# A change to a kernel

A Trainium2 kernel in raw Bass. Each change is traced through the code before it is run; then its result is given, and at the end why.

## The inputs

From the reference program:

~~~python
D_MODEL = 1024
BATCH = 1
SEQ = 512
DEPTH = 1
DEC_BATCH = 1
DEC_SEQ = 1024
PAST_LEN = 128
MIX_DIM = D_MODEL
POOL_WINDOWS = (2, 4, 8, 16)
N_POOL_GROUPS = len(POOL_WINDOWS)
POOL_DIM = MIX_DIM // 2
POOL_GROUP_DIM = POOL_DIM // N_POOL_GROUPS
N_HEADS = 8
QK_NOPE_DIM = 64
QK_ROPE_DIM = 32
V_HEAD_DIM = 64
ATTN_DIM = N_HEADS * V_HEAD_DIM
Q_LORA_RANK = 384
KV_LORA_RANK = 256
ROPE_THETA = 10000.0
Q_BLOCK = 128
IN_PROJ_DIM = POOL_DIM + Q_LORA_RANK + KV_LORA_RANK + QK_ROPE_DIM
N_EXPERTS = 16
CAPACITY_FACTOR = 2
FFN_HIDDEN = 512
LN_EPS = 1e-5
RMS_EPS = 1e-6
DEEPNORM_ALPHA = (2.0 * DEPTH) ** 0.25
DEEPNORM_BETA = (8.0 * DEPTH) ** -0.25
kernel_name = "hybrid_pool_mla_expert_choice_encoder"
_drawn_inputs = setup_inputs
def setup_inputs(seed: int = 0) -> dict:
    key = jax.random.key(seed)
    ks = jax.random.split(key, 24)
    f32 = jnp.float32
    L = DEPTH
    def nrm(k, shape, scale):
        return jax.random.normal(k, shape, f32) * scale
    return {
        "x_prompt": jax.random.normal(ks[0], (BATCH, SEQ, D_MODEL), f32),
        "x_sample": jax.random.normal(ks[1], (DEC_BATCH, DEC_SEQ, D_MODEL), f32),
        "ln_in_g": 1.0 + nrm(ks[2], (D_MODEL,), 0.02),
        "ln_in_b": nrm(ks[3], (D_MODEL,), 0.02),
        "w_in": nrm(ks[4], (L, D_MODEL, IN_PROJ_DIM), D_MODEL ** -0.5),
        "w_pool": nrm(ks[5], (L, N_POOL_GROUPS, POOL_GROUP_DIM, POOL_GROUP_DIM), POOL_GROUP_DIM ** -0.5),
        "pool_scale": 1.0 + nrm(ks[6], (L, POOL_DIM), 0.1),
        "q_norm_g": 1.0 + nrm(ks[7], (L, Q_LORA_RANK), 0.02),
        "w_uq": nrm(ks[8], (L, Q_LORA_RANK, N_HEADS * (QK_NOPE_DIM + QK_ROPE_DIM)), Q_LORA_RANK ** -0.5),
        "kv_norm_g": 1.0 + nrm(ks[9], (L, KV_LORA_RANK), 0.02),
        "w_ukv": nrm(ks[10], (L, KV_LORA_RANK, N_HEADS * (QK_NOPE_DIM + V_HEAD_DIM)), KV_LORA_RANK ** -0.5),
        "w_o": nrm(ks[11], (L, MIX_DIM, D_MODEL), MIX_DIM ** -0.5 * DEEPNORM_BETA),
        "ln1_g": 1.0 + nrm(ks[12], (L, D_MODEL), 0.02),
        "ln1_b": nrm(ks[13], (L, D_MODEL), 0.02),
        "w_router": nrm(ks[14], (L, D_MODEL, N_EXPERTS), D_MODEL ** -0.5),
        "w_gate": nrm(ks[15], (L, N_EXPERTS, D_MODEL, FFN_HIDDEN), D_MODEL ** -0.5),
        "w_up": nrm(ks[16], (L, N_EXPERTS, D_MODEL, FFN_HIDDEN), D_MODEL ** -0.5),
        "w_down": nrm(ks[17], (L, N_EXPERTS, FFN_HIDDEN, D_MODEL), FFN_HIDDEN ** -0.5 * DEEPNORM_BETA),
        "ln2_g": 1.0 + nrm(ks[18], (L, D_MODEL), 0.02),
        "ln2_b": nrm(ks[19], (L, D_MODEL), 0.02),
    }
def setup_inputs(seed=0):
    import zlib
    import numpy as np
    out = dict(_drawn_inputs(seed))
    spreads = {}
    factors = {'ln_in_b': 2.879,
     'q_norm_g': 8.0,
     'kv_norm_g': 8.0,
     'ln2_g': 24.351,
     'ln2_b': 23.88,
     'pool_scale': 4.472,
     'ln1_g': 2.677,
     'ln1_b': 3.73}
    for name, (base, spread) in spreads.items():
        noise = np.random.default_rng([zlib.crc32(name.encode()), seed]).standard_normal(out[name].shape)
        drawn = base * np.exp(spread * noise) if base else spread * noise
        out[name] = __import__('jax').numpy.asarray(drawn.astype(out[name].dtype))
    for name, factor in factors.items():
        out[name] = (out[name] * factor).astype(out[name].dtype)
    return out
~~~

## The kernel

This version passes the check below. Parts that the changes do not touch are left out, as marked.

~~~python
from contextlib import ExitStack
import concourse.bass as bass
from concourse import mybir
import numpy as np
F32, F32R, U32, I32 = mybir.dt.float32, mybir.dt.float32r, mybir.dt.uint32, mybir.dt.int32
ALU, ACT, AX = mybir.AluOpType, mybir.ActivationFunctionType, mybir.AxisListType
P = 128
D = 1024
S_SAMPLE, S_PROMPT = 1024, 512
T = S_SAMPLE + S_PROMPT
N_TILES = T // P
SAMPLE_TILES = S_SAMPLE // P
POOL_WINDOWS = (2, 4, 8, 16)
POOL_DIM, GROUP = 512, 128
N_HEADS, NOPE, ROPE, V_DIM = 8, 64, 32, 64
# ... lines 16 to 18 left out
N_EXPERTS, FFN = 16, 512
CAP_SAMPLE, CAP_PROMPT = 2 * S_SAMPLE // N_EXPERTS, 2 * S_PROMPT // N_EXPERTS
# ... lines 21 to 23 left out
KD = D // P
QT_, KVT_ = Q_RANK // P, KV_RANK // P
class Scope:
    def __init__(self, nc, ctx):
        self.nc, self.ctx, self.sems = nc, ctx, []
    def sb(self, name, shape, dt=F32):
        return self.ctx.enter_context(self.nc.sbuf_tensor(name, shape, dt))
    def ps(self, name, shape=(P, 512)):
        return self.ctx.enter_context(self.nc.psum_tensor(name, list(shape), F32))
    def sem(self, name):
        self.sems.append(self.ctx.enter_context(self.nc.semaphore(name)))
        return self.sems[-1]
# ... lines 36 to 38 left out
    for n, after in zip(numbers, numbers[1:] + [None]):
# ... lines 40 to 48 left out
def f32(ap):
    return ap.bitcast(F32)
def phase_project(nc, ident, dram, late, handed):
    with ExitStack() as ctx:
# ... lines 53 to 59 left out
        RING = Kept.RING
        w_raw = late.shared[:, :].rearrange("p (r c) -> p r c", r=RING)
        w_hi, w_lo = handed.w_hi, handed.w_lo
# ... lines 63 to 74 left out
        KR = 2 * ROPE
        q_g, kv_g = m.sb("q_norm_gain", [P, QT_]), m.sb("kv_norm_gain", [P, KVT_])
        qT, kvT = m.sb("qT", [P, QT_, 2 * P]), m.sb("kvT", [P, KVT_, 2 * P])
        qT_hi, qT_lo = m.sb("qT_hi", [P, QT_, 2 * P], F32R), m.sb("qT_lo", [P, QT_, 2 * P], F32R)
        kvT_hi, kvT_lo = m.sb("kvT_hi", [P, KVT_, 2 * P], F32R), m.sb("kvT_lo", [P, KVT_, 2 * P], F32R)
        krT_hi, krT_lo = m.sb("krT_hi", [KR, 2 * P], F32R), m.sb("krT_lo", [KR, 2 * P], F32R)
        uT, u_stored = late.uT, late.u_stored
        ps_tr = [m.ps(f"ps_transpose{b}") for b in range(2)]
        ps_lat = [m.ps(f"ps_lat{b}") for b in range(2)]
        ps_u = [m.ps(f"ps_u{b}") for b in range(2)]
        ps_qr, ps_kv = m.ps("ps_latT_q_rope"), m.ps("ps_latT_kv")
        x_loaded = [m.sem(f"a_x_loaded{s}") for s in range(2)]
        consts_loaded, ln_loaded = m.sem("a_consts_loaded"), m.sem("a_ln_loaded")
        ln_g_loaded = m.sem("a_ln_g_loaded")
        w_loaded = [m.sem(f"a_w_loaded{s}") for s in range(RING)]
        w_hi_done, w_lo_done = m.sem("a_w_hi_done"), m.sem("a_w_lo_done")
# ... lines 91 to 104 left out
        filled = m.sem("a_filled")
        N_BLOCKS = N_TILES // 2
        PAIRS = N_BLOCKS // 2
# ... lines 108 to 111 left out
        late.done_with = [x.num for x in m.sems]
        block = ctx.enter_context(nc.Block())
        @block.sync
        def _(sp):
# ... lines 116 to 118 left out
            def load_w(c):
                if c >= RING:
                    sp.wait_ge(w_lo_done, c - RING + 1)
                if c < KD:
                    sp.dma_start(w_raw[:, c % RING, :], dram["w_in"][c * P:(c + 1) * P, :]).then_inc(w_loaded[c % RING], 16)
                else:
                    dst = w_raw[:, c % RING, 0:512].rearrange("p (h v) -> p h v", v=V_DIM)
                    sp.dma_start(dst, w_ukv_v[c - KD][:, :, NOPE:]).then_inc(w_loaded[c % RING], 16)
# ... lines 127 to 315 left out
        def _(dve):
# ... lines 317 to 335 left out
            def rest_x0T(j, s, slot):
                for h in range(2):
                    dve.wait_ge(tr_hi_done, 2 * (2 * j + s) + h + 1)
                    hi = x0T_hi[slot][:, 4 * h:4 * h + 4, s * P:(s + 1) * P]
# ... lines 340 to 342 left out
            def scale_latents(j, s, position):
# ... lines 344 to 356 left out
                both = k_rope[:, s, 0:KR].rearrange("p (d c) -> p d c", d=2)
# ... lines 358 to 564 left out
def phase_attention(nc, ident, dram, late, handed):
    with ExitStack() as ctx:
        m = Scope(nc, ctx)
        BLK = 512
        PAIRS, BLOCKS, UNITS = N_HEADS // 2, 6, 12
        steps = [(b, [t]) if b % 3 < 2 else (b, [2 * t, 2 * t + 1])
                 for b in range(BLOCKS) for t in range(4 if b % 3 < 2 else 2)]
        STEPS, HALVES = len(steps), 2 * len(steps)
        first_step = [[b for b, _ in steps].index(b) for b in range(BLOCKS)]
# ... lines 574 to 588 left out
        latent_hi, latent_lo = handed.w_hi, handed.w_lo
        k_hi, k_lo = m.sb("k_hi", [P, 2, T], F32R), m.sb("k_lo", [P, 2, T], F32R)
        q_hi, q_lo = handed.rounded_queries(latent_hi), handed.rounded_queries(latent_lo)
        q_table, q_work = m.sb("q_table", [P, S_SAMPLE]), m.sb("q_work", [P, BLK])
# ... lines 593 to 602 left out
        u_in, sum_a, sum_b = (late.shared[:, x * W_MAX:(x + 1) * W_MAX] for x in range(3))
        counted = late.shared[:, 3 * W_MAX:4 * W_MAX]
        inv_count = counted[:, PAD:PAD + S_SAMPLE]
        PIECE = 260
        ps_s = [m.ps(f"ps_scores{s}", (P, 1024)) for s in range(2)]
        ps_t = [m.ps(f"ps_probsT{s}") for s in range(2)]
        ps_k = [ps_s[0][:, 0:BLK], ps_s[0][:, BLK:2 * BLK], ps_s[1][:, 0:BLK]]
        ps_q, ps_o = m.ps("ps_q"), m.ps("ps_o")
        ps_k_first = [None, None, ps_o[:, :]]
        FIRST_PROMPT_KEYS = 2
        IN_QUERY_BANK = (1, 5, 7, 9)
        BANK_FREE_AFTER = {2: 1, 3: 3, 4: 4, 5: 2, 6: 5, 7: 6, 8: 7, 9: 8, 10: 9}
        QUERY_FREE_AFTER = {2: 2, 4: 6, 5: 8}
        ps_unit = [(ps_q if u in IN_QUERY_BANK else ps_s[1][:, BLK:2 * BLK] if u == UNITS - 1 else ps_o)[:, 0:2 * P] for u in range(UNITS)]
# ... lines 617 to 622 left out
        wq_widened, w_hi_done, w_lo_done = handed.wq_widened, handed.w_hi_done, handed.w_lo_done
        k_done, k_hi_done, k_lo_done = m.sem("b_k_done"), m.sem("b_k_hi_done"), m.sem("b_k_lo_done")
# ... lines 625 to 627 left out
        t_done, t_hi_done, t_lo_done = m.sem("b_t_done"), m.sem("b_t_hi_done"), m.sem("b_t_lo_done")
# ... lines 629 to 634 left out
        used_by_project, late.done_with = late.done_with, [x.num for x in m.sems if x not in by_pool_queue]
# ... lines 636 to 640 left out
        def _(sp):
# ... lines 642 to 698 left out
            for s in range(2):
                sp.wait_ge(o_stored[s], 32 * PAIRS)
        @block.gpsimd
        def _(pool):
# ... lines 703 to 714 left out
            for start, n in ((0, S_SAMPLE), (S_SAMPLE, S_PROMPT)):
# ... lines 716 to 720 left out
                for g, window in enumerate(POOL_WINDOWS):
# ... lines 722 to 732 left out
                    while size < window:
                        src, dst, other = dst, other, dst
                        half = size // 2
                        lo, hi = reach + half, width - (reach - 1) - half
                        by_pieces(dst, src, src, lo, hi, ALU.add, left=half, right=half)
                        reach, size = lo, 2 * size
                    body = slice(PAD, PAD + n)
                    by_pieces(dst, dst, counted, PAD, PAD + n, ALU.mult)
                    by_pieces(dst, dst, u_in, PAD, PAD + n, ALU.subtract)
# ... lines 742 to 753 stand in the diff
                act.activation(handed.query_weights(latent_hi), handed.wq_as_rows(), ACT.Copy).then_inc(w_hi_done, 1)
            def round_q(i, b):
                act.wait_ge(q_rotated, BLOCKS * i + b + 1)
                if b != 0 or not isinstance(i, int) or i > 0:
                    act.wait_ge(s_done, STEPS * i + (first_step[b - 1] if b else first_step[-1] - STEPS))
                act.activation(q_hi[:, b % 2, :], q_work[:, :], ACT.Copy).then_inc(q_hi_done, 1)
            def round_probsT(i, n):
                unit = unit_of[n]
                for h in range(2):
                    act.wait_ge(o_done, UNITS * i + max(unit - 1, 0))
                    act.wait_ge(t_done, HALVES * i + 2 * n + h + 1)
                    act.activation(pT_hi[unit % 2][half_place(n, h)], ps_t[h][:, :].rearrange("p (k t) -> p k t", t=P),
                                   ACT.Copy).then_inc(t_hi_done, 1)
            def exponent(i, n):
                tiles = steps[n][1]
                act.wait_ge(t_done, HALVES * i + 2 * max(n - 1, 0))
# ... lines 770 to 778 left out
            def copy_low(i, unit):
                act.wait_ge(o_done, UNITS * i + unit + 1)
                act.wait_ge(o_added, UNITS * i + max(unit - 1, 0))
                act.activation(o_low[:, unit % 2, :], ps_unit[unit][V_DIM:P, :], ACT.Copy).then_inc(o_low_copied, 1)
            def round_keys(i, blocks=range(3), bank=ps_k):
                for blk in blocks:
                    act.wait_ge(k_done, 3 * i + blk + 1)
                    for head in range(2):
                        act.activation(k_hi[NOPE:P, head, blk * BLK:(blk + 1) * BLK],
                                       bank[blk][head * NOPE:(head + 1) * NOPE, :], ACT.Copy).then_inc(k_hi_done, 1)
            def step(i, first=False, last=False):
                for n in range(STEPS):
# ... lines 791 to 795 left out
                    in_block = n - first_step[steps[n][0]]
# ... lines 797 to 800 left out
                        round_q(*ahead)
                    if first and n == FIRST_PROMPT_KEYS:
# ... lines 803 to 808 stand in the diff
                round_probsT(i, STEPS - 1)
                if not last:
# ... lines 811 to 820 left out
            with act.Fori(1, PAIRS - 1) as i:
                step(i)
            step(PAIRS - 1, last=True)
        @block.vector
        def _(dve):
            def widen_weights(i):
                dve.wait_ge(wq_loaded, 16 * (i + 1))
                dve.wait_ge(w_lo_done, 3 * i)
                handed.widen_query_weights(nc)
            def rest_key_weights(i):
                dve.wait_ge(w_hi_done, 2 * i + 1)
                nc.vector.tensor_tensor(handed.key_weights(latent_lo), handed.wk_as_rows(), f32(handed.key_weights(latent_hi)),
                                        ALU.subtract).then_inc(w_lo_done, 1)
            def rest_query_weights(i, head):
                dve.wait_ge(w_hi_done, 2 * i + 2)
                nc.vector.tensor_tensor(handed.query_weights(latent_lo, head), handed.wq_wide[:, :, head, :],
                                        f32(handed.query_weights(latent_hi, head)), ALU.subtract).then_inc(w_lo_done, 1)
            def rotate(i, b):
# ... lines 839 to 844 left out
                nc.vector.tensor_tensor(q_work[:, :], ps_q[:, :], q_table[:, position:position + BLK], ALU.mult).then_inc(q_rotated, 1)
            def rest_q(i, b):
                dve.wait_ge(q_hi_done, BLOCKS * i + b + 1)
                nc.vector.tensor_tensor(q_lo[:, b % 2, :], q_work[:, :], f32(q_hi[:, b % 2, :]), ALU.subtract).then_inc(q_lo_done, 1)
# ... lines 849 to 928 left out
        def _(pe):
            def key_block(i, blk, bank=ps_k):
                if blk == 0:
                    pe.wait_ge(w_lo_done, 3 * i + 1)
                for k in range(KVT_):
                    w_hi, w_lo = (handed.key_weights(x)[:, k, :] for x in (latent_hi, latent_lo))
# ... lines 935 to 937 left out
            def query_block(i, b):
# ... lines 939 to 947 left out
                for k in range(QT_):
                    w_hi, w_lo = (handed.query_weights(x, head)[:, k, :] for x in (latent_hi, latent_lo))
# ... lines 950 to 975 left out
            def transpose_probs(i, n):
                for h in range(2):
                    pe.wait_ge(exp_done, 2 * STEPS * i + 2 * n + h + 1)
                    pe.wait_ge(t_lo_done, HALVES * i + max(2 * n + h - 1, 0))
                    for k in range(4):
                        last = nc.tensor.transpose(ps_t[h][:, k * P:(k + 1) * P],
                                                   probs[:, n % 2, (4 * h + k) * P:(4 * h + k + 1) * P], ident[:, :])
                    last.then_inc(t_done, 1)
            def outputs(i, unit, part=0, n=STEPS - 1, last_pair=False):
# ... lines 985 to 990 left out
                pe.wait_ge(t_lo_done, HALVES * i + 2 * last_step[unit] + 2)
# ... lines 992 to 995 left out
                for k in range(part * nk // parts, (part + 1) * nk // parts):
                    both = v_parts[:, start // P + k, head, :, :].rearrange("p a v -> p (a v)")
                    nc.tensor.matmul(ps_unit[unit], both, pT_hi[unit % 2][:, k, :], start=k == 0, stop=False)
# ... lines 999 to 1004 stand in the diff
                if blk == 0:
                    query_block(0, 0)
            def step(i, first=False, last=False):
                for n in range(STEPS):
# ... lines 1009 to 1015 left out
                    if ahead and n == (1 if first and n < first_step[1] else first_step[steps[n][0]]):
# ... lines 1017 to 1030 left out
                    last_half = nc.tensor.matmul(ps_q[inv_as_rows], row_sum[:, half, :, :].rearrange("p h t -> p (h t)"), ident[:, :],
                                                 start=half == 0, stop=half == 1)
                last_half.then_inc(sums_turned, 1)
# ... lines 1034 to 1039 stand in the diff
            step(PAIRS - 1, last=True)
class Kept:
    RING, SMALL = 5, 4160
    def __init__(self, m):
        self.uT, self.inv_row = m.sb("uT_then_o_out", [P, 4, 2 * P]), m.sb("inv_row", [2 * N_TILES, P])
        self.o_out = self.uT[0:V_DIM, :, :].rearrange("p (b g) t -> p b (g t)", b=2)
        self.u_stored = m.sem("u_stored")
# ... lines 1047 to 1061 stand in the diff
        self.wq_loaded, self.wk_loaded = m.sem("wq_loaded"), m.sem("wk_loaded")
        self.wq_widened, self.w_hi_done, self.w_lo_done = m.sem("wq_widened"), m.sem("w_hi_done"), m.sem("w_lo_done")
        self.kv_loaded, self.q_loaded = [m.sem(f"kv_loaded{x}") for x in range(3)], [m.sem(f"q_loaded{x}") for x in range(3)]
    POOL_COLS, LATENT_COLS, REST_COLS = slice(0, 512), slice(512, 1024), slice(1024, 1024 + P)
    def queries(self, w, blk):
        return w[:, 3:6, self.POOL_COLS] if blk == 2 else w[:, 0:3, self.POOL_COLS if blk else self.LATENT_COLS]
    def keys(self, part, blk):
        if blk == 0:
            return self.first_keys[:, part * 1024:(part + 1) * 1024].rearrange("p (k t) -> p k t", k=KVT_)
        w = (self.w_hi, self.w_lo)[part]
        return w[:, 6:8, self.POOL_COLS] if blk == 2 else w[:, 3:5, self.LATENT_COLS]
    def rounded_queries(self, w):
        return w[:, 5:7, self.LATENT_COLS]
    def key_weights(self, w):
        return w[:, 0:KVT_, self.REST_COLS]
    def query_weights(self, w, head=None):
        return w[:, KVT_:KD, self.REST_COLS] if head is None else w[:, KVT_ + head:KD:2, self.REST_COLS]
    def wk_as_rows(self):
        return self.wk_raw[:, :, :, :].rearrange("p t h c -> p t (h c)")
    def wq_as_rows(self):
        return self.wq_wide[:, :, :, :].rearrange("p t h c -> p (t h) c")
    def widen_query_weights(self, nc):
        half = ROPE // 2
        for dst, src, size in ((0, NOPE, ROPE), (ROPE, NOPE + half, half), (ROPE + half, NOPE, half), (2 * ROPE, 0, NOPE)):
            nc.vector.tensor_copy(self.wq_wide[:, :, :, dst:dst + size], self.wq_raw[:, :, :, src:src + size]).then_inc(self.wq_widened, 1)
    def load_keys(self, sp, dram, blk):
        cols = slice(blk * 512, (blk + 1) * 512)
        for x, part in enumerate(("hi", "lo")):
            sp.dma_start(f32(self.keys(x, blk)), dram["kvT_" + part].rearrange("(k p) t -> p k t", p=P)[:, :, cols]).then_inc(self.kv_loaded[blk], 16)
    def load_queries(self, sp, dram, blk):
        cols = slice(blk * 512, (blk + 1) * 512)
        for part, w in (("hi", self.w_hi), ("lo", self.w_lo)):
            sp.dma_start(f32(self.queries(w, blk)), dram["qT_" + part].rearrange("(k p) t -> p k t", p=P)[:, :, cols]).then_inc(self.q_loaded[blk], 16)
    def load_weights(self, nc, sp, dram, q_column, head):
        w_q = dram["w_uq"].rearrange("(t p) (h c) -> p t (h c)", p=P, c=QK)
        w_k = dram["w_ukv"].rearrange("(t p) (h c) -> t p h c", p=P, c=NOPE + V_DIM)
        sp.dma_start(self.wq_raw[:, :, :, :].rearrange("p t h c -> p t (h c)"),
                     w_q[:, :, bass.ds(q_column, 2 * QK)]).then_inc(self.wq_loaded, 16)
        for k in range(KVT_):
            sp.dma_start(self.wk_raw[:, k, :, :], w_k[k][:, bass.ds(head, 2), 0:NOPE]).then_inc(self.wk_loaded, 16)
class ExpertWeights:
    CHUNK, HALF, N_CHUNKS = 2048, FFN // 2, 6
    EARLY = 4
    GATE, UP, DOWN = (0, 2), (1, 3), (4, 5)
    def __init__(self, m, dram, late):
        self.dram = dram
# ... lines 1108 to 1114 stand in the diff
    def load(self, sp, e, c):
        if c in self.DOWN:
            rows = slice((c - 4) * 2 * P, (c - 3) * 2 * P)
            src = self.dram["w_down"][bass.ds(e, 1), rows, :].rearrange("e (k p) d -> p (e k) d", p=P)
            dst = self.raw[c].rearrange("p (k d) -> p k d", d=D)
# ... lines 1120 to 1125 left out
def phase_mix(nc, ident, dram, route, experts, late, first_rows):
    with ExitStack() as ctx:
        m = Scope(nc, ctx)
# ... lines 1129 to 1135 stand in the diff
        x0, x1, acc = m.sb("x0_again", [P, 2, D]), m.sb("x1", [P, 2, D]), m.sb("acc_out", [P, 2, D])
        ln_g, ln_b = m.sb("ln1_g_all", [P, D]), m.sb("ln1_b_all", [P, D])
# ... lines 1138 to 1151 left out
        value, index = m.sb("topk_value", [P, CAP_SAMPLE + CAP_PROMPT]), m.sb("topk_index", [P, CAP_SAMPLE + CAP_PROMPT], U32)
        lists = m.sb("topk_lists", [P, 2, P])
        turned_second = m.sb("topk_turned_second", [P, 2, 2, N_EXPERTS])
        first_wins, token_f = m.sb("topk_first_wins", [P, 2, N_EXPERTS]), m.sb("topk_token_f", [P, 2, N_EXPERTS])
# ... lines 1156 to 1167 stand in the diff
        pool_hi_done, pool_lo_done = m.sem("c_pool_hi_done"), m.sem("c_pool_lo_done")
        x0_loaded = [m.sem(f"c_x0_loaded{s}") for s in range(2)]
# ... lines 1170 to 1268 left out
        def _(pool):
# ... lines 1270 to 1272 left out
            pool.memset(affinity[:, :], 0.0).then_inc(filled, 1)
            pool.memset(left[(JOIN - 1) % 2][:, :], -1.0).then_inc(filled, 1)
            pool.memset(affT[:, :], -1.0).then_inc(filled, 1)
            pool.memset(lists[:, :, :], 0.0).then_inc(filled, 1)
            pool.memset(w_router[:, :, :], 0.0).then_inc(filled, 1)
            pool.wait_ge(filled, 7)
# ... lines 1279 to 1283 left out
            pool.wait_ge(ln_loaded, 48)
            def scale_attention(s, slot):
                pool.wait_ge(mix_loaded[slot], 16 * ((s - slot) // 2 + 1) if isinstance(s, int) else 8 * (s - slot) + 16)
                pool.wait_ge(inv_loaded[slot], 32 * ((s - slot) // 2 + 1) if isinstance(s, int) else 16 * (s - slot) + 32)
                pool.tensor_tensor(mix_raw[:, slot, :, :], mix_raw[:, slot, :, :], inv_rows[:, slot, :, :], ALU.mult).then_inc(mix_scaled, 1)
# ... lines 1289 to 1305 left out
            for c in range(experts.EARLY - 1):
                pool.wait_ge(experts.hi_done, c + 1)
                pool.tensor_tensor(experts.lo[c][:, :], experts.raw[c], f32(experts.hi[c][:, :]), ALU.subtract).then_inc(experts.lo_done, 1)
        @block.scalar
        def _(act):
            def round_attention(s, slot):
                act.wait_ge(mix_scaled, s + 1)
                if not isinstance(s, int) or s >= 2:
                    act.wait_ge(wo_done, s - 1)
                act.activation(mix_hi[:, slot, 4:8, :], mix_raw[:, slot, :, :], ACT.Copy).then_inc(mix_hi_done, 1)
# ... lines 1316 to 1327 stand in the diff
                if has(s, 2):
                    act.wait_ge(logits_done, s - 1)
                    act.activation(logitsT[:, :], ps_r[:, 0:P], ACT.Copy).then_inc(logits_copied, 1)
                if has(s, -1) and not (isinstance(s, int) and s + 1 >= N_TILES):
                    round_attention(s + 1, 1 - slot)
                    round_pool(s + 1, 1 - slot)
                if has(s, 1):
# ... lines 1335 to 1337 left out
                    act.activation(acc[:, 1 - slot, :], x1[:, 1 - slot, :], ACT.Copy, scale=ALPHA).then_inc(acc_done, 1)
# ... lines 1339 to 1342 left out
                if has(s, 1):
                    for h in range(2):
# ... lines 1345 to 1347 left out
                        act.activation(x1T[:, 4 * h:4 * h + 4, :], ps_t[h][:, :].rearrange("p (k t) -> p k t", t=P),
                                       ACT.Copy).then_inc(t_copied, 1)
            steps(act, step)
            act.wait_ge(wo_done, N_TILES)
            for c in range(experts.EARLY):
                act.wait_ge(experts.loaded[c], 16)
                act.activation(experts.hi[c][:, :], experts.raw[c], ACT.Copy).then_inc(experts.hi_done, 1)
            act.wait_ge(topk_step, LAST_VALUES)
            for part in range(4):
                to, got = list_of(part, value, 1)
                act.activation(to, got, ACT.Copy).then_inc(values_listed, 1)
        @block.vector
        def _(dve):
            def scale_attention(s, slot):
                dve.wait_ge(mix_loaded[slot], 16 * ((s - slot) // 2 + 1) if isinstance(s, int) else 8 * (s - slot) + 16)
                dve.wait_ge(inv_loaded[slot], 32 * ((s - slot) // 2 + 1) if isinstance(s, int) else 16 * (s - slot) + 32)
                nc.vector.tensor_tensor(mix_raw[:, slot, :, :], mix_raw[:, slot, :, :], inv_rows[:, slot, :, :], ALU.mult).then_inc(mix_scaled, 1)
            def rest_attention(s, slot):
                dve.wait_ge(mix_hi_done, s + 1)
                nc.vector.tensor_tensor(mix_lo[:, slot, 4:8, :], mix_raw[:, slot, :, :], f32(mix_hi[:, slot, 4:8, :]),
                                        ALU.subtract).then_inc(mix_lo_done, 1)
            def rest_pool(s, slot):
                dve.wait_ge(pool_hi_done, s + 1)
# ... lines 1371 to 1384 stand in the diff
            dve.wait_ge(ln_loaded, 48)
            dve.wait_ge(filled, 7)
            now, buffer, n_steps = affT, 0, 0
            def topk_round(r, rows, size, first=False, replace=(None, None)):
# ... lines 1389 to 1400 left out
                nc.vector.max_index(index[rows, 8 * r:8 * r + 8], eight, now[rows, 0:size]).then_inc(topk_step, 1)
# ... lines 1402 to 1411 left out
            def step(s, slot=None):
# ... lines 1413 to 1421 left out
                if has(s, 2):
# ... lines 1423 to 1426 left out
                    nc.vector.tensor_scalar(affinity[:, rows_of(s - 2)], e_logits[:, :], e_inv[:, :], None, ALU.mult).then_inc(r_aff_done, 1)
# ... lines 1428 to 1493 left out
            nc.vector.tensor_tensor(token_f[:, :, :], first(0), turned_second[:, 0, :, :], ALU.subtract).then_inc(merge_step, 1)
            dve.wait_ge(merge_step, 3)
            nc.vector.tensor_tensor(token_f[:, :, :], token_f[:, :, :], first_wins[:, :, :], ALU.mult).then_inc(merge_step, 1)
# ... lines 1497 to 1501 left out
            nc.vector.tensor_scalar(route["rows"][1], token_f[:, 1, :], 2.0, second_half[:, 0:1], ALU.mult, ALU.add).then_inc(lists_copied, 1)
        @block.tensor
        def _(pe):
            def pool_product(s, slot):
                pe.wait_ge(d_loaded[slot], 16 * ((s - slot) // 2 + 1) if isinstance(s, int) else 8 * (s - slot) + 16)
                for g in range(4):
                    last = nc.tensor.matmul(ps_t[0][:, g * P:(g + 1) * P], w_pool[:, g, :], d[slot][:, g, :], start=True, stop=True)
                last.then_inc(pool_done, 1)
            def output_slices(s, slot, order):
# ... lines 1511 to 1519 stand in the diff
                return last
            def step(s, slot=None):
# ... lines 1522 to 1529 stand in the diff
                    if not isinstance(s, int) or s >= 2:
                        pe.wait_ge(summed, s - 1)
                    output_slices(s, slot, range(0, 3))
# ... lines 1533 to 1541 left out
                if has(s, -1) and not (isinstance(s, int) and s + 1 >= N_TILES):
                    pool_product(s + 1, 1 - slot)
# ... lines 1544 to 1556 left out
                if isinstance(s, int) and s == 1:
                    pe.wait_ge(ln_loaded, 48)
# ... lines 1559 to 1580 left out
class ExpertRows:
    def __init__(self, m):
        self.sample, self.prompt = m.sb("x_rows_sample", [CAP_SAMPLE, D]), m.sb("x_rows_prompt_halves", [P, D // 2])
        self.into = (self.sample[:, :], self.prompt[:, :])
        self.gathered = [m.sem(f"rows_gathered{q}") for q in range(2)]
    def sources(self, dram):
        return dram["x1"], dram["x1"].rearrange("t (h c) -> (t h) c", h=2)
class OutputNorm:
    EARLY, FIX = 4, N_TILES
# ... lines 1590 to 1596 left out
    def __init__(self, nc, m, dram, experts, g_wide, b_wide, unused, unused_early, fixed):
        self.nc, self.dram = nc, dram
        self.rows = experts.rows + [fixed[:, :]]
        self.ln_g, self.ln_b = m.sb("ln2_g_all", [P, D]), m.sb("ln2_b_all", [P, D])
        self.g_wide, self.b_wide, self.unused, self.unused_early = g_wide, b_wide, unused, unused_early
        self.stats, self.moments = m.sb("ln2_stats", [P, 2, 2, 6]), m.sb("ln2_moments", [P, N_TILES + 1, 2])
        self.rstd, self.minus_mean = m.sb("ln2_rstd", [P, N_TILES + 1]), m.sb("ln2_minus_mean", [P, N_TILES + 1])
        self.half_neg, self.eps, self.carrier = m.sb("e_minus_half", [P, 2]), m.sb("e_eps", [P, 2]), m.sb("e_wait_carrier", [P, 1])
        again = range(self.EARLY, self.EARLY + experts.N_CHUNKS)
        self.loaded = [experts.loaded[n - self.EARLY] if n in again else m.sem(f"e_loaded{n}") for n in range(N_TILES)]
        self.loaded_by_experts = [16 * N_EXPERTS if n in again else 0 for n in range(N_TILES)]
        self.stored, self.early_stored = m.sem("e_stored"), m.sem("e_early_stored")
        (self.consts_loaded, self.filled, self.widened, self.stats_part, self.stats_by_vector, self.stats_by_scalar, self.eps_added,
         self.rstd_done, self.z_done, self.scaled, self.y_by_pool, self.y_by_vector) = (m.sem("e_" + x) for x in (
             "consts_loaded", "filled", "widened", "stats_part", "stats_by_vector", "stats_by_scalar", "eps_added",
             "rstd_done", "z_done", "scaled", "y_by_pool", "y_by_vector"))
# ... lines 1613 to 1641 left out
        name, first = ("y_sample", 0) if t < SAMPLE_TILES else ("y_prompt", SAMPLE_TILES)
# ... lines 1643 to 1668 left out
        act.activation(unused, a, ACT.Copy, scale=1.0 / D, accum_out=self.moments[lanes, n, 0:1]).then_inc(self.stats_by_scalar, 1)
# ... lines 1670 to 1674 left out
    def scale(self, act, n):
# ... lines 1676 to 1678 left out
        act.activation(y, y, ACT.Copy, scale=self.rstd[:, n:n + 1]).then_inc(self.scaled, 1)
# ... lines 1680 to 1689 left out
    def product(self, dve, n):
        lanes = self.lanes(n)
        self.wait_stats(dve, n)
        self.nc.vector.scalar_tensor_tensor(out=self.rows[n], in0=self.rows[n], scalar=self.moments[lanes, n, 0:1],
                                            in1=self.g_wide[lanes, :], op0=ALU.subtract, op1=ALU.mult).then_inc(self.z_done, 1)
    def finish(self, dve, n):
# ... lines 1696 to 1698 left out
        self.nc.vector.scalar_tensor_tensor(out=y, in0=y, scalar=self.rstd[lanes, n:n + 1], in1=self.b_wide[lanes, :],
                                            op0=ALU.mult, op1=ALU.add).then_inc(self.y_by_vector, 1)
def phase_experts(nc, ident, dram, route, experts, first_rows, late):
    with ExitStack() as ctx:
        m = Scope(nc, ctx)
        CS, CP = CAP_SAMPLE, CAP_PROMPT
        N = CS + CP
        FT = FFN // P
        CHUNK, HALF, N_CHUNKS = experts.CHUNK, experts.HALF, experts.N_CHUNKS
        GATE, UP, DOWN = experts.GATE, experts.UP, experts.DOWN
        raw, loaded = experts.raw, experts.loaded
        w_hi = experts.hi + [m.sb(f"w_hi{c}", [P, CHUNK], F32R) for c in range(experts.EARLY, N_CHUNKS)]
        w_lo = experts.lo + [m.sb(f"w_lo{c}", [P, CHUNK], F32R) for c in range(experts.EARLY, N_CHUNKS)]
# ... lines 1712 to 1714 left out
        beside = 2 * experts.CHUNK
        g, u, sg, h = (late.shared[:, beside + x * 2 * N:beside + (x + 1) * 2 * N].rearrange("p (b n) -> p b n", b=2) for x in range(4))
        hT = m.sb("hT_hi_lo", [P, FT, 2 * N], F32R)
        y_s, y_p, y_p_rest = m.sb("y_sample_rows", [CS, D]), m.sb("y_prompt_rows", [CP, D]), m.sb("y_prompt_rest", [CP, D])
        gather_at = [m.sb(f"gather_at{q}", [P, 1], U32) for q in range(2)]
        scatter_at = [m.sb(f"scatter_at{q}", [P, 1], U32) for q in range(2)]
        gate_now = [m.sb(f"gate_now{q}", [P, 1]) for q in range(2)]
        carrier, zero = m.sb("d_wait_carrier", [P, 1]), m.sb("d_zero", [P, 1])
        ps_gu, ps_xx = m.ps("ps_gate_up", (P, D)), m.ps("ps_xT", (P, D))
        ps_g, ps_u = ps_gu[:, 0:D // 2], ps_gu[:, D // 2:D]
        ps_x = [ps_xx[:, b * D // 2:(b + 1) * D // 2] for b in range(2)]
        ps_ys, ps_yp = m.ps("ps_y_sample", (P, D)), m.ps("ps_y_prompt", (P, D))
        ps_turn = [ps_x[pair % 2].rearrange("p (k t) -> p k t", t=2 * P) for pair in range(4)]
        hi_done, lo_done = experts.hi_done, experts.lo_done
# ... lines 1729 to 1742 left out
        norm = OutputNorm(nc, m, dram, experts, ps_xx, ps_gu, ps_ys, x_rows, y_p)
        block = ctx.enter_context(nc.Block())
        @block.sync
        def _(sp):
# ... lines 1747 to 1753 left out
            sp.wait_ge(lo_done, N_CHUNKS * (N_EXPERTS - 1) + norm.EARLY // 2)
# ... lines 1755 to 1763 left out
            sp.wait_ge(norm.early_stored, 16 * norm.EARLY)
            sp.wait_ge(norm.stored, 16 * (N_TILES - norm.EARLY))
# ... lines 1766 to 1949 left out
        def _(dve):
# ... lines 1951 to 1953 left out
            def rest_x(e, pair):
                dve.wait_ge(x_hi_done, 4 * e + pair + 1)
                hi = f32(xT[:, pair:pair + 5:4, 0:N])
# ... lines 1957 to 2044 left out
        def _(pe):
# ... lines 2046 to 2074 left out
            def down(e, last_expert=False):
                pe.wait_ge(ys_scaled, e)
                hi = slice(0, CS)
# ... lines 2078 to 2158 left out
def build(nc, phases="ABCD"):
# ... lines 2160 to 2166 left out
    dram["y_prompt"] = nc.dram_tensor("y_prompt", (S_PROMPT, D), F32, kind="ExternalOutput").ap()
    dram["y_sample"] = nc.dram_tensor("y_sample", (S_SAMPLE, D), F32, kind="ExternalOutput").ap()
    with ExitStack() as ctx:
        m = Scope(nc, ctx)
        ident = m.sb("ident", [P, P])
        ident_zero = m.sem("ident_zero")
        with nc.Block() as block:
            @block.gpsimd
            def _(pool):
                pool.memset(ident[:, :], 0.0).then_inc(ident_zero, 1)
                pool.wait_ge(ident_zero, 1)
                pool.affine_select(out=ident[:, :], in_=ident[:, :], compare_op=ALU.not_equal, fill=1.0, base=0,
# ... lines 2179 to 2185 stand in the diff
                phase_attention(nc, ident, dram, late, handed)
        tokens, gates = m.sb("route_token", [P, 2, N_EXPERTS], U32), m.sb("route_gate", [P, 2, N_EXPERTS])
# ... lines 2188 to 2193 left out
        if "D" in phases:
# ... lines 2195 to 2205 left out
~~~

## The check

Each version is built for the chip and then run in the instruction-level simulator with its race detector on. The run must end, and the outputs must be finite and agree with the reference within bounds. A version can fail by a data race, a semaphore race, a deadlock, NaN or inf, wrong values, a read of memory that it has not written, or a refusal by the build. The simulator fills memory that was never written with NaN and refuses most reads of bytes that still belong to an earlier tile.

## Change 1, to the kernel above

~~~diff
--- before.py
+++ after.py
@@ -742,12 +742,18 @@
                     pool.wait_ge(window_step, steps)
                     pool.dma_start(dram["dT"][g * GROUP:(g + 1) * GROUP, start:start + n], dst[:, body]).then_inc(d_stored, 16)
             pool.wait_ge(d_stored, 16 * loads)
+            pool.wait_ge(late.consts_loaded, 32)
+            pool.tensor_tensor(late.w_pool, late.w_pool, late.pool_scale, ALU.mult).then_inc(late.wp_scaled, 1)
         @block.scalar
         def _(act):
             def round_key_weights(i):
                 act.wait_ge(wk_loaded, 32 * (i + 1))
                 act.wait_ge(k_done, 3 * i)
                 act.activation(handed.key_weights(latent_hi), handed.wk_as_rows(), ACT.Copy).then_inc(w_hi_done, 1)
+            def round_output_weights(k):
+                act.wait_ge(k_done, 3 * PAIRS)
+                act.wait_ge(late.w_loaded[k], 16)
+                act.activation(handed.first_keys[:, k * D:(k + 1) * D], late.shared[:, k * D:(k + 1) * D], ACT.Copy).then_inc(late.w_hi_done, 1)
             def round_query_weights(i):
                 act.wait_ge(wq_widened, 4 * (i + 1))
                 act.wait_ge(q_done, BLOCKS * i)
@@ -803,6 +809,8 @@
                         round_keys(i, (2,), ps_k_first)
                     if n == first_step[2] and not last:
                         round_key_weights(i + 1)
+                    if last and n in (first_step[3], first_step[4]):
+                        round_output_weights((first_step[3], first_step[4]).index(n))
                     if n == first_step[4] + 1 and not last:
                         round_query_weights(i + 1)
                 copy_low(i, UNITS - 3)
@@ -999,6 +1007,13 @@
                     last = nc.tensor.matmul(ps_unit[unit], both, pT_lo[unit % 2][:, k, :], start=False, stop=k == nk - 1)
                 if part == parts - 1:
                     last.then_inc(o_done, 1)
+            def pool_product():
+                pe.wait_ge(late.wp_scaled, 1)
+                pe.wait_ge(late.d_loaded, 16)
+                pe.wait_ge(t_lo_done, HALVES * PAIRS)
+                for g in range(4):
+                    last = nc.tensor.matmul(ps_t[0][:, g * P:(g + 1) * P], late.w_pool[:, g, :], late.first_d[:, g, :], start=True, stop=True)
+                last.then_inc(late.pool_done, 1)
             for blk in range(2):
                 pe.wait_ge(kv_loaded[blk], 32)
                 key_block(0, blk)
@@ -1034,6 +1049,8 @@
                 if not last:
                     key_block(i + 1, 2)
                 outputs(i, UNITS - 1)
+                if last:
+                    pool_product()
             step(0, first=True)
             with pe.Fori(1, PAIRS - 1) as i:
                 step(i)
@@ -1047,15 +1064,17 @@
         self.o_late_stored = [m.sem(f"o_late_stored{x}") for x in range(2)]
         self.inv_stored = m.sem("inv_stored")
         self.shared = m.sb("w_in_raw_then_windows_then_w_o_raw", [P, self.RING * IN_DIM])
+        self.first_keys = m.sb("x0T_hi0_then_first_keys_then_w_hi0", [P, KD * 2 * P], F32R)
         self.w_pool, self.pool_scale, self.first_d = (
             self.shared[:, self.SMALL + x * 512:self.SMALL + (x + 1) * 512].rearrange("p (g d) -> p g d", g=4) for x in range(3))
         self.w_loaded = [m.sem(f"w_o_loaded{k}") for k in range(4)]
         self.consts_loaded, self.d_loaded = m.sem("w_pool_loaded"), m.sem("first_d_loaded")
+        self.wp_scaled, self.pool_done, self.w_hi_done = m.sem("w_pool_scaled"), m.sem("pool_product_done"), m.sem("w_o_hi_done")
         self.v_stored = [m.sem(f"v_stored{s}") for s in range(2)]
         self.done_with = []
 class AttentionStart:
-    def __init__(self, m):
-        self.first_keys = m.sb("x0T_hi0_then_first_keys", [P, KD * 2 * P], F32R)
+    def __init__(self, m, late):
+        self.first_keys = late.first_keys
         self.w_hi, self.w_lo = m.sb("w_in_hi_then_latents", [P, KD, IN_DIM], F32R), m.sb("w_in_lo_then_latents", [P, KD, IN_DIM], F32R)
         self.wq_raw, self.wk_raw = m.sb("wq_raw", [P, QT_, 2, QK]), m.sb("wk_raw", [P, KVT_, 2, NOPE])
         self.wq_wide = m.sb("wq_wide", [P, QT_, 2, P])
@@ -1108,7 +1127,7 @@
         own = m.sb("w_raw", [P, self.N_CHUNKS - 2, self.CHUNK])
         self.raw = [late.shared[:, c * self.CHUNK:(c + 1) * self.CHUNK] for c in range(2)] + [own[:, c, :] for c in range(self.N_CHUNKS - 2)]
         self.rows = [self.raw[t // 2][:, t % 2 * D:(t % 2 + 1) * D] for t in range(N_TILES)]
-        self.hi = [m.sb(f"w_hi{c}", [P, self.CHUNK], F32R) for c in range(self.EARLY)]
+        self.hi = [late.first_keys] + [m.sb(f"w_hi{c}", [P, self.CHUNK], F32R) for c in range(1, self.EARLY)]
         self.lo = [m.sb(f"w_lo{c}", [P, self.CHUNK], F32R) for c in range(self.EARLY)]
         self.loaded = [m.sem(f"expert_loaded{c}") for c in range(self.N_CHUNKS)]
         self.hi_done, self.lo_done = m.sem("expert_hi_done"), m.sem("expert_lo_done")
@@ -1129,7 +1148,7 @@
         w_raw = experts.rows[0:KD]
         w_hi = [experts.hi[k // 2][:, k % 2 * D:(k % 2 + 1) * D] for k in range(KD)]
         w_lo = [experts.lo[k // 2][:, k % 2 * D:(k % 2 + 1) * D] for k in range(KD)]
-        w_pool, pool_scale = late.w_pool, late.pool_scale
+        w_pool = late.w_pool
         d = [late.first_d, m.sb("d1", [P, 4, P])[:, :, :]]
         mix_raw, inv_rows = m.sb("mix_raw", [P, 2, 4, P]), m.sb("inv_rows", [P, 2, 4, P])
         mix_hi, mix_lo = m.sb("mix_hi", [P, 2, KD, P], F32R), m.sb("mix_lo", [P, 2, KD, P], F32R)
@@ -1156,12 +1175,12 @@
         ps_mix = [m.ps(f"ps_mix{s}", (P, D)) for s in range(2)]
         ps_t = [m.ps(f"ps_x1T{s}") for s in range(2)]
         ps_r, ps_a = m.ps("ps_router"), m.ps("ps_affinity")
-        consts_loaded, ln_loaded, filled = late.consts_loaded, m.sem("c_ln_loaded"), m.sem("c_filled")
-        wp_scaled = m.sem("c_wp_scaled")
+        ln_loaded, filled = m.sem("c_ln_loaded"), m.sem("c_filled")
+        first_half_lo = m.sem("c_first_half_lo")
         d_loaded = [late.d_loaded, m.sem("c_d_loaded1")]
-        pool_done = m.sem("c_pool_done")
+        pool_done = late.pool_done
         w_loaded = late.w_loaded + [m.sem(f"c_w_loaded{k}") for k in range(4, KD)]
-        w_hi_done, w_lo_done = m.sem("c_w_hi_done"), m.sem("c_w_lo_done")
+        w_hi_done, w_lo_done = late.w_hi_done, m.sem("c_w_lo_done")
         mix_loaded = [m.sem(f"c_mix_loaded{s}") for s in range(2)]
         inv_loaded, mix_scaled = [m.sem(f"c_inv_loaded{s}") for s in range(2)], m.sem("c_mix_scaled")
         mix_hi_done, mix_lo_done = m.sem("c_mix_hi_done"), m.sem("c_mix_lo_done")
@@ -1316,12 +1335,11 @@
             def round_pool(s, slot):
                 act.wait_ge(pool_done, s + 1)
                 act.activation(mix_hi[:, slot, 0:4, :], ps_t[0][:, :].rearrange("p (k t) -> p k t", t=P), ACT.Copy).then_inc(pool_hi_done, 1)
-            for k in range(KD):
+            round_pool(0, 0)
+            for k in range(2, KD):
                 act.wait_ge(w_loaded[k], 16)
                 act.activation(w_hi[k], w_raw[k], ACT.Copy).then_inc(w_hi_done, 1)
-                if k == 0:
-                    round_pool(0, 0)
-                elif k == 3:
+                if k == 3:
                     round_attention(0, 0)
             def step(s, slot=None):
                 slot = s % 2 if slot is None else slot
@@ -1371,14 +1389,15 @@
                 nc.vector.tensor_tensor(mix_lo[:, slot, 0:4, :], ps_t[0][:, :].rearrange("p (k t) -> p k t", t=P),
                                         f32(mix_hi[:, slot, 0:4, :]), ALU.subtract).then_inc(pool_lo_done, 1)
             nc.vector.tensor_reduce(second_half[:, :], ident[:, CAP_PROMPT:2 * CAP_PROMPT], op=ALU.add, axis=AX.X).then_inc(half_known, 1)
-            dve.wait_ge(consts_loaded, 32)
-            nc.vector.tensor_tensor(w_pool, w_pool, pool_scale, ALU.mult).then_inc(wp_scaled, 1)
             for k in range(KD):
                 dve.wait_ge(w_hi_done, k + 1)
+                if k == 0:
+                    nc.vector.tensor_tensor(w_lo[0][:, 0:512], w_raw[0][:, 0:512], f32(w_hi[0][:, 0:512]), ALU.subtract).then_inc(first_half_lo, 1)
+                    rest_pool(0, 0)
+                    nc.vector.tensor_tensor(w_lo[0][:, 512:D], w_raw[0][:, 512:D], f32(w_hi[0][:, 512:D]), ALU.subtract).then_inc(w_lo_done, 1)
+                    continue
                 nc.vector.tensor_tensor(w_lo[k], w_raw[k], f32(w_hi[k]), ALU.subtract).then_inc(w_lo_done, 1)
-                if k == 0:
-                    rest_pool(0, 0)
-                elif k == 3:
+                if k == 3:
                     scale_attention(0, 0)
                     rest_attention(0, 0)
             scale_attention(1, 1)
@@ -1511,9 +1530,11 @@
                 for n in order:
                     first = isinstance(s, int) and s == 0
                     k = (FIRST_ORDER if first else K_ORDER)[n]
-                    if first:
+                    if first and n:
                         pe.wait_ge(w_lo_done, n + 1)
                     for h in range(2):
+                        if first and n == 0:
+                            pe.wait_ge(w_lo_done if h else first_half_lo, 1)
                         cols = slice(h * 512, (h + 1) * 512)
                         last = three_passes(nc, ps_mix[slot][:, cols], mix_hi[:, slot, k, :], mix_lo[:, slot, k, :],
                                             w_hi[k][:, cols], w_lo[k][:, cols], n == 0, n == KD - 1)
@@ -1522,8 +1543,6 @@
                 slot = s % 2 if slot is None else slot
                 if has(s, 0):
                     if isinstance(s, int) and s == 0:
-                        pe.wait_ge(wp_scaled, 1)
-                        pool_product(0, 0)
                         pe.wait_ge(pool_lo_done, 1)
                     else:
                         pe.wait_ge(mix_lo_done, s + 1)
@@ -2179,7 +2198,7 @@
                                    pattern=[[-1, P]], channel_multiplier=1).then_inc(ident_zero, 1)
         late = Kept(m)
         with ExitStack() as both:
-            handed = AttentionStart(Scope(nc, both))
+            handed = AttentionStart(Scope(nc, both), late)
             if "A" in phases:
                 phase_project(nc, ident, dram, late, handed)
             if "B" in phases:
~~~

### Trace

1. The diff, hunk by hunk.
 - Attention, pool: waits `late.consts_loaded` 32, multiplies `late.w_pool` by `late.pool_scale` in place, and increments `late.wp_scaled`.
 - Attention, scalar: new `round_output_weights(k)` copies `late.shared[:, k*D:(k+1)*D]` into `handed.first_keys`, called in the last pair at two steps.
 - Attention, tensor: new `pool_product()` into `ps_t[0]`, called after the last `outputs`.
 - `Kept` takes over `first_keys` and gains `wp_scaled`, `pool_done`, `w_hi_done`; `AttentionStart` borrows `first_keys`.
 - `ExpertWeights.hi[0]` becomes `late.first_keys`.
 - Mix: names now come from `late`, with a new `first_half_lo`; scalar rounds k = 2..7 only, after `round_pool(0, 0)`.
 - Mix, vector: the scaling goes and k = 0 is split into two halves. Mix, tensor: half-wise wait for n = 0; the first `pool_product` goes.
 - `build` passes `late`.

2. Pool multiply. `w_pool` and `pool_scale` are [128, 4, 128] views of `shared` from column 4160, 512 columns each. With IN_PROJ_DIM = 512+384+256+32 = 1184, and IN_DIM taken as that, `shared` has 5920 columns and the last view ends at 5696. The w_o rows use columns 0..4095, and four windows fit below 4160 if W_MAX is 1040, which SMALL suggests. The multiply therefore touches neither. Both operands are SBUF, legal for GpSimd. The value 32 is the count the removed vector wait used on the same semaphore. The loads themselves stand in unprinted lines.

3. Does anything still read `first_keys` when scalar overwrites it? Steps per block are 4, 4, 2, 4, 4, 2, so STEPS = 20 and `first_step` = [0, 4, 8, 10, 14, 18]. The calls fall at n = 10 (k = 0, columns 0..1023) and n = 14 (k = 1, columns 1024..2047). The printed user in attention is `keys(part, 0)`, read by `key_block(·, 0)`. `act.wait_ge(k_done, 3 * PAIRS)` asks for 12, all three blocks of all four pairs. The last, `key_block(i + 1, 2)`, is issued in pair 2, so the count is met without pair 3. The Trainium skill says matmuls complete in program order, so 12 covers every reader, and the key loads preceded those readers. This closes.

4. Can scalar hang at n = 10 on `late.w_loaded[0]`? The load is on a queue whose lines are left out. If it stood behind a store of the last pair's outputs that needs scalar's later steps there would be a cycle. The buffer name `..._then_w_o_raw` and the persistent semaphore indicate a load made early, once pool's windows are finished, and the printed window work waits on nothing from scalar. No printed line shows a cycle; the placement stays unseen.

5. `pool_product` in attention. It waits `wp_scaled` 1, `d_loaded` 16 and `t_lo_done` 40 * 4 = 160. Each transposed half gives one `t_hi_done` (scalar) and then one `t_lo_done` (vector), and `transpose_probs` itself reuses the bank on `t_lo_done`. So 160 means the last reader of `ps_t[0]` has finished. Four products with `start=True, stop=True` go to disjoint columns of one bank; a later start clears bits, not data, by the Trainium skill, and nothing accumulates afterwards. All earlier PE work of the pair is already queued, so waiting here holds back no output. Is `first_d` loaded by then? Its load is unprinted, with the same reservation as step 4.

6. The product is read in mix under another tensor, mix's `ps_t[0]`. Are these the same bytes? Attention allocates `ps_s` as two of 1024 columns (banks 0-3), then `ps_t` (4, 5), then `ps_q`, `ps_o` (6, 7). Mix allocates `ps_mix` as two of 1024 (0-3), then `ps_t` (4, 5), then `ps_r`, `ps_a`. Both fill eight banks in that order, so `ps_t[0]` is bank 4 in each, given the same allocation from the bottom after release. These are plain PSUM tensors, and the memory holds the data across phases by the Trainium skill. `act.wait_ge(pool_done, s + 1)` with s = 0 meets the one increment. Does mix write bank 4 earlier? Its next printed writer is `pool_product(1, 1)`, after `pe.wait_ge(pool_lo_done, 1)`, when both scalar and vector have read it. The bytes are written by PE before the read.

7. Later `pool_done` values. `pool_product(1, 1)` takes the count to 2 and `round_pool(1, ·)` waits 2. `d_loaded[0]` keeps counting: 16 for s = 0, 32 for s = 2. PE no longer waits `wp_scaled` in mix, but its own queue did so in attention. `Kept`'s new semaphores, `wp_scaled`, `pool_done` and `w_hi_done`, belong to its scope, not to the lists `done_with` takes from `m.sems`, so the phase clears do not reach them.

8. w_hi counts in mix. `late.w_hi_done` arrives at 2, then k = 2..7 bring it to 8; vector waits k+1 for k = 0..7. Addresses: `w_hi[0]` = `first_keys[:, 0:1024]`, `w_hi[1]` = `[:, 1024:2048]`, as written in step 3. `w_raw[0]` is `raw[0][:, 0:1024]` = `shared[:, 0:1024]`, the source scalar read. Vector's read of it loses the in-phase `w_loaded` wait, but scalar waited on it before the increment vector waits on.

9. Vector k = 0: the first half increments `first_half_lo`; `rest_pool(0, 0)` waits `pool_hi_done` 1, which scalar gives first thing; the second half increments `w_lo_done` to 1. k = 1..7 give 2..8, so unprinted waits on that total keep their meaning. At k = 3, scalar rounds w[3], then waits `mix_scaled`; vector gets `w_hi_done` 4 first and scales. No cycle.

10. PE, s = 0, n = 0: h = 0 waits `first_half_lo` and reads columns 0..511; h = 1 waits `w_lo_done` 1 and reads 512..1023. Is k = 0 at n = 0? The old wait of 1 at n = 0 covered only `w_lo[0]`, so `FIRST_ORDER[0]` must be 0. n = 1 waits 2, n = 7 waits 8. `mix_lo[:, 0, 0:4]` is covered by `pool_lo_done` 1. Closed.

11. Space. `first_keys` is 2048 columns, equal to CHUNK. Project and attention hold the same total, and later phases trade one 8 KiB tensor for another. Experts rewrite `hi[0]` only after `wo_done` reaches N_TILES. The removed names `consts_loaded`, `pool_scale` and `wp_scaled` have no remaining printed use in mix.

12. Weighing. The printed waits cover every new access. The riskiest is the read of attention's bank 4 through mix's `ps_t[0]`, closed by `act.wait_ge(pool_done, s + 1)` and the matching bank order. The residual doubt is a hang at n = 10 if the unprinted w_o loads sit too late. The forecast is a pass.

Verdict before the run: it passes the check (chance of passing: 77 in 100).

### Result

The version read memory that it had not written, or went out of bounds.

~~~text
RuntimeError: Attempt to read data for psum tensor ps_x1T0 (id: 17) accessed memory that's potentially conflicting with
  - ps_probsT0 (line 32, 
~~~

## Why change 1 failed

Another version passed the same check. Against the failing version:

~~~diff
--- before.py
+++ after.py
@@ -79,7 +79,7 @@
         kvT_hi, kvT_lo = m.sb("kvT_hi", [P, KVT_, 2 * P], F32R), m.sb("kvT_lo", [P, KVT_, 2 * P], F32R)
         krT_hi, krT_lo = m.sb("krT_hi", [KR, 2 * P], F32R), m.sb("krT_lo", [KR, 2 * P], F32R)
         uT, u_stored = late.uT, late.u_stored
-        ps_tr = [m.ps(f"ps_transpose{b}") for b in range(2)]
+        ps_tr = [late.ps_pair[:, b * 512:(b + 1) * 512] for b in range(2)]
         ps_lat = [m.ps(f"ps_lat{b}") for b in range(2)]
         ps_u = [m.ps(f"ps_u{b}") for b in range(2)]
         ps_qr, ps_kv = m.ps("ps_latT_q_rope"), m.ps("ps_latT_kv")
@@ -605,7 +605,7 @@
         inv_count = counted[:, PAD:PAD + S_SAMPLE]
         PIECE = 260
         ps_s = [m.ps(f"ps_scores{s}", (P, 1024)) for s in range(2)]
-        ps_t = [m.ps(f"ps_probsT{s}") for s in range(2)]
+        ps_t = [late.ps_pair[:, s * BLK:(s + 1) * BLK] for s in range(2)]
         ps_k = [ps_s[0][:, 0:BLK], ps_s[0][:, BLK:2 * BLK], ps_s[1][:, 0:BLK]]
         ps_q, ps_o = m.ps("ps_q"), m.ps("ps_o")
         ps_k_first = [None, None, ps_o[:, :]]
@@ -1071,6 +1071,7 @@
         self.consts_loaded, self.d_loaded = m.sem("w_pool_loaded"), m.sem("first_d_loaded")
         self.wp_scaled, self.pool_done, self.w_hi_done = m.sem("w_pool_scaled"), m.sem("pool_product_done"), m.sem("w_o_hi_done")
         self.v_stored = [m.sem(f"v_stored{s}") for s in range(2)]
+        self.ps_pair = m.ps("ps_turns_then_gate_up", (P, D))
         self.done_with = []
 class AttentionStart:
     def __init__(self, m, late):
@@ -1173,7 +1174,7 @@
         turned_second = m.sb("topk_turned_second", [P, 2, 2, N_EXPERTS])
         first_wins, token_f = m.sb("topk_first_wins", [P, 2, N_EXPERTS]), m.sb("topk_token_f", [P, 2, N_EXPERTS])
         ps_mix = [m.ps(f"ps_mix{s}", (P, D)) for s in range(2)]
-        ps_t = [m.ps(f"ps_x1T{s}") for s in range(2)]
+        ps_t = [late.ps_pair[:, s * 512:(s + 1) * 512] for s in range(2)]
         ps_r, ps_a = m.ps("ps_router"), m.ps("ps_affinity")
         ln_loaded, filled = m.sem("c_ln_loaded"), m.sem("c_filled")
         first_half_lo = m.sem("c_first_half_lo")
@@ -1739,7 +1740,7 @@
         scatter_at = [m.sb(f"scatter_at{q}", [P, 1], U32) for q in range(2)]
         gate_now = [m.sb(f"gate_now{q}", [P, 1]) for q in range(2)]
         carrier, zero = m.sb("d_wait_carrier", [P, 1]), m.sb("d_zero", [P, 1])
-        ps_gu, ps_xx = m.ps("ps_gate_up", (P, D)), m.ps("ps_xT", (P, D))
+        ps_gu, ps_xx = late.ps_pair, m.ps("ps_xT", (P, D))
         ps_g, ps_u = ps_gu[:, 0:D // 2], ps_gu[:, D // 2:D]
         ps_x = [ps_xx[:, b * D // 2:(b + 1) * D // 2] for b in range(2)]
         ps_ys, ps_yp = m.ps("ps_y_sample", (P, D)), m.ps("ps_y_prompt", (P, D))
~~~

`pool_product()` writes the four pool products into attention's `ps_t[0]`, a tensor named `ps_probsT0` that `m.ps` allocates inside `phase_attention`'s own `ExitStack`. Mix then allocates a different tensor, `ps_x1T0`, and `round_pool(0, 0)` reads it with `act.activation(mix_hi[:, slot, 0:4, :], ps_t[0][:, :]...)`. The diff has removed `pool_product(0, 0)` from mix's tensor queue, so nothing writes under the name `ps_x1T0` before that read. The message, as far as it is printed, names this pair: a read for `ps_x1T0` touches memory that potentially conflicts with `ps_probsT0`. The deciding rule is the stated check, which refuses a read of bytes that still belong to an earlier tile. `rest_pool(0, 0)` on vector reads the same tensor.

The repair allocates `ps_pair` once in `Kept` and takes `ps_t` from it in attention and in mix, so writer and reader share one tensor. Project's `ps_tr` becomes two views of it and the experts' `ps_gu` becomes `ps_pair` itself, which keeps each phase at eight banks.

On a chip the bytes are likely the same: the message shows the two tensors overlapping, both phases allocate in matching order, `pool_done` orders the read, and the Trainium skill says nothing resets PSUM data within a process. Only the checker objects, though this was not run on a chip. For the checker the repair is a real cure, since writer and reader share one tensor.

The trace in hindsight. Step 6 went wrong. It saw the very place, "The product is read in mix under another tensor, mix's `ps_t[0]`", and closed it with "The bytes are written by PE before the read". It assumed that equal addresses were enough. The check as stated refuses a read of bytes that still belong to an earlier tile, and the printed lines `m.ps(f"ps_probsT{s}")` and `m.ps(f"ps_x1T{s}")` show two tensors in two scopes. The diff itself gives the contrast: `first_keys`, which also crosses the phases, was moved into `Kept`, while the bank was not.

Step 12 ranked this access as the riskiest and closed it with `act.wait_ge(pool_done, s + 1)` and the matching bank order. The wait orders the accesses and the bank order gives equal addresses; neither does anything about ownership. The bank arithmetic of step 6 agrees with the overlap that the message reports. The doubt in step 4 about a hang at n = 10 was not what the run met first, and the passing version keeps those waits unchanged.

To carry over. When a change moves a PSUM write into an earlier phase than its read, check that both sides use one tensor whose scope spans the two phases; a matching bank order and a semaphore do not satisfy a checker that tracks which tensor the bytes belong to.
